# A change to a kernel

A Trainium2 kernel in raw Bass. Each change is traced through the code before it is run; then its result is given, and at the end why.

## The inputs

From the reference program:

~~~python
D_MODEL = 1024
BATCH = 1
SEQ = 256
DEPTH = 2
GRID_W = 64
CTX_LEN = 256
EPS = 1e-6
N_MOD = 6
HEAD_DIM = 64
N_Q_HEADS = 8
N_KV_HEADS = 2
Q_PER_KV = N_Q_HEADS // N_KV_HEADS
WINDOW = 128
ATTN_BLOCK = 128
BAND = 3 * ATTN_BLOCK
ROPE_BASE = 10000.0
FNET_GROUPS = 4
FNET_GROUP_DIM = 128
FNET_WIDTH = FNET_GROUPS * FNET_GROUP_DIM
HYENA_WIDTH = 512
HYENA_ORDER = 2
SHORT_CONV = 3
FILTER_EMB = 33
FILTER_BANDS = (FILTER_EMB - 1) // 2
FILTER_HIDDEN = 64
DECAY_TARGET = 1e-2
FAST_DECAY_PCT = 0.3
SLOW_DECAY_PCT = 1.5
ATTN_WIDTH = N_Q_HEADS * HEAD_DIM
KV_WIDTH = N_KV_HEADS * HEAD_DIM
N_BRANCHES = 3
Q_OFF = 0
K_OFF = Q_OFF + ATTN_WIDTH
V_OFF = K_OFF + KV_WIDTH
F_OFF = V_OFF + KV_WIDTH
H_OFF = F_OFF + FNET_WIDTH
G_OFF = H_OFF + (HYENA_ORDER + 1) * HYENA_WIDTH
IN_WIDTH = G_OFF + N_BRANCHES * D_MODEL
N_EXPERTS = 16
N_GROUPS = 4
EXPERTS_PER_GROUP = N_EXPERTS // N_GROUPS
TOP_K = 2
EXPERT_FF = 1024
EXPERT_BLOCK = 128
~~~

The reference program's inputs, by name, type and shape:

~~~text
x: float32 [1, 256, 1024]
c: float32 [1, 1024]
ctx: float32 [1, 256, 1024]
c_ctx: float32 [1024]
w_mod: float32 [2, 1024, 6144]
b_mod: float32 [2, 6144]
norm_mix: float32 [2, 1024]
norm_ffn: float32 [2, 1024]
w_in: float32 [2, 1024, 5888]
attn_sink: float32 [2, 8]
conv_w: float32 [2, 3, 1536]
conv_b: float32 [2, 1536]
filt_w1: float32 [2, 33, 64]
filt_b1: float32 [2, 64]
filt_freq: float32 [2, 64]
filt_w2: float32 [2, 64, 64]
filt_b2: float32 [2, 64]
filt_w3: float32 [2, 64, 2048]
hyena_bias: float32 [2, 2, 512]
w_branch_attn: float32 [2, 512, 1024]
w_branch_fnet: float32 [2, 512, 1024]
w_branch_hyena: float32 [2, 512, 1024]
w_out: float32 [2, 1024, 1024]
w_router: float32 [1024, 16]
b_router: float32 [16]
w_exp_gate: float32 [2, 16, 1024, 1024]
w_exp_up: float32 [2, 16, 1024, 1024]
w_exp_down: float32 [2, 16, 1024, 1024]
norm_final: float32 [1024]
~~~

## The kernel

This version passes the check below. Parts that the changes do not touch are left out, as marked.

~~~python
from contextlib import ExitStack
import concourse.bass as bass
from concourse import mybir
F32 = mybir.dt.float32
F32R = mybir.dt.float32r
I32 = mybir.dt.int32
ALU = mybir.AluOpType
ACT = mybir.ActivationFunctionType
AX = mybir.AxisListType
P = 128
D = 1024
KB = D // P
SEQ = 256
DEPTH = 2
# ... lines 15 to 26 left out
W_OFF = {"q": 0, "kv": 512, "f": 768, "v": 1280, "x1": 1792, "x2": 2304, "ga": 2816, "gf": 3840, "gh": 4864}
# ... lines 28 to 41 left out
def tokens_of(l):
    return [0, 1, 2, 3] if l < DEPTH - 1 else [0, 1]
def plan_jobs(l):
    T = tokens_of(l)
    S = list(range(len(T) // 2))
    out = []
    def job(who, *name):
        out.append((name, who))
    for tb in range(4):
# ... lines 51 to 53 left out
        for tb in T:
            job("act", "in", l, c, tb)
    for tb in T:
        job("dve", "in", l, "q", tb)
    for tb in range(4):
        job("dve", "in", l, "kv", tb)
    for tb in T:
        job("act", "in", l, "f", tb)
    for tb in range(4):
        job("act", "kT", l, tb)
    for tb in T:
# ... lines 65 to 89 left out
    for tb in T:
# ... lines 91 to 98 left out
    for tb in T:
        for half in range(2):
            job("dve", "mT", l, tb, half)
    for n in range(2):
        for tb in T:
            job("dve", "o", l, n, tb)
    for tb in T:
        for half in range(2):
            job("act", "hT", l, 1, tb, half)
    for tb in T:
        job("act", "r", l, tb)
    job("dve", "cnt", l)
    return out
def filter_jobs(l, g):
# ... lines 113 to 125 stand in the diff
        jobs += [(n, "dve") for n in ([(kind, l, i)] if kind == "mod" else filter_jobs(l, i))]
    for l in range(DEPTH):
        jobs += plan_jobs(l)
    order = [n for n, _ in jobs]
    taker = dict(jobs)
    DONE = {n: i + 1 for i, n in enumerate(order)}
    TAKEN, seen = {}, {"act": 0, "dve": 0}
    for n in order:
        seen[taker[n]] += 1
        TAKEN[n] = seen[taker[n]]
    def w_in(l, name, n, cols):
        o = W_OFF[name] + n * CH
        return A["w_in"][l, :, o:o + cols].rearrange("(k p) n -> p k n", p=P)
    mix = []
    for l in range(DEPTH):
        for c in range(12):
            mix.append((("mod", l, c), A["w_mod"][l, :, c * CH:(c + 1) * CH].rearrange("(k p) n -> p k n", p=P),
                        ("mod", l, c)))
    layer_start = []
    for l in range(DEPTH):
        layer_start.append(len(mix))
        last = tokens_of(l)[-1]
        for c in ("v", "x1", "x2", "q", "kv", "f"):
            mix.append((("in", l, c), w_in(l, c, 0, 256 if c == "kv" else CH), ("in", l, c, 3 if c == "kv" else last)))
        for br, (g, wb) in enumerate((("ga", "w_branch_attn"), ("gf", "w_branch_fnet"), ("gh", "w_branch_hyena"))):
            mix.append((("g", l, br, 0), w_in(l, g, 0, CH), ("g", l, br, 0, last)))
            mix.append((("g", l, br, 1), w_in(l, g, 1, CH), ("g", l, br, 1, last)))
            mix.append((("b", l, br), A[wb][l].rearrange("(k p) n -> p k n", p=P), ("b", l, br, 1, last)))
        for n in range(2):
            mix.append((("o", l, n), A["w_out"][l, :, n * CH:(n + 1) * CH].rearrange("(k p) n -> p k n", p=P),
                        ("o", l, n, last)))
    slot_at, loads, base_loads, n_mix = {}, [0] * N_RAW, [], 0
    for l in range(DEPTH):
        until = layer_start[l + 1] if l + 1 < DEPTH else len(mix)
        for key, _, _ in mix[n_mix:until]:
            s = n_mix % 2 if key[0] == "mod" else (n_mix - layer_start[l]) % 2
# ... lines 162 to 165 left out
        base_loads.append(list(loads))
        loads = [x + PER_LAYER // N_RAW for x in loads]
    SPLIT = [(key, last) for key, _, last in mix if key[0] in ("mod", "in", "g", "o")]
    SPLIT_NO = {key: i for i, (key, _) in enumerate(SPLIT)}
    ctx = ExitStack()
    with ctx:
        def sb(name, shape, dt=F32):
            return ctx.enter_context(nc.sbuf_tensor(name, shape, dt))
        def sem(name):
            return ctx.enter_context(nc.semaphore(name))
# ... lines 176 to 221 left out
        A_bc = work[:, 0:2048].rearrange("p (s n) -> p s n", s=2)
        B_bc = work[:, 2048:4096].rearrange("p (s n) -> p s n", s=2)
        G_bc = work[:, 4096:6144].rearrange("p (s n) -> p s n", s=2)
        hrow = work[:, 6144:8192].rearrange("p (i n) -> p i n", i=2)
# ... lines 226 to 237 left out
        got_a = lent(0, 4096).rearrange("p (i n) -> p i n", i=4)
# ... lines 239 to 277 left out
        sink = sb("sink", [P, DEPTH, NH])
        fcol = sb("fcol", [64, DEPTH, 3])
        stat = sb("stat", [P, 5, 4])
# ... lines 281 to 284 left out
        w_tok = sb("w_tok", [P, 2, 4])
# ... lines 286 to 293 left out
        spec_dram = nc.dram_tensor("spec_dram", (DEPTH, P, 2 * 5 * HY), F32, kind="Internal").ap()
        x_dram = nc.dram_tensor("x_dram", (P * 2, D), F32, kind="Internal").ap()
        mod_dram = nc.dram_tensor("mod_dram", (DEPTH, 2, 6, D), F32, kind="Internal").ap()
        hp_dram = nc.dram_tensor("hp_dram", (DEPTH * 2, SEQ + 2, 3 * HY), F32, kind="Internal").ap()
        ys_dram = nc.dram_tensor("ys_dram", (P * NE, D), F32, kind="Internal").ap()
        ys_over = [nc.dram_tensor(f"ys_over{l}", (P * NE * OVER_BLOCKS[l], D), F32, kind="Internal").ap()
                   for l in range(DEPTH)]
        h2_of = [nc.dram_tensor(f"h2_dram{l}", (P * len(tokens_of(l)), D), F32, kind="Internal").ap() for l in range(DEPTH)]
        row_tok_of = [nc.dram_tensor(f"row_tok{l}", (P * ROWS_PER_PART, 1), I32, kind="Internal").ap()
                      for l in range(DEPTH)]
        slot_loaded = [sem(f"slot_loaded{i}") for i in range(6)]
        const_loaded = sem("const_loaded")
        small_loaded = sem("small_loaded")
        c_loaded = sem("c_loaded")
        c_ready = sem("c_ready")
        c_low = sem("c_low")
        mm_done = sem("mm_done")
        act_took = sem("act_took")
        dve_took = sem("dve_took")
        dve_step = sem("dve_step")
        act_step = sem("act_step")
        mod_stored = sem("mod_stored")
        zero_ready = sem("zero_ready")
# ... lines 317 to 322 stand in the diff
        filt_loaded = sem("filt_loaded")
        four_loaded = sem("four_loaded")
        bias_loaded = sem("bias_loaded")
        sin_in = sem("sin_in")
        spec_stored = sem("spec_stored")
        spec_loaded = sem("spec_loaded")
        x_loaded = sem("x_loaded")
        x_stored = sem("x_stored")
        split_hi = sem("split_hi")
        split_lo = sem("split_lo")
        split_used = sem("split_used")
        hT_high = sem("hT_high")
        mT_high = sem("mT_high")
        sin_out = sem("sin_out")
# ... lines 337 to 369 left out
        got_loaded = [sem(f"got_loaded{i}") for i in range(4)]
        got_ready = sem("got_ready")
        combined = sem("combined")
# ... lines 373 to 375 left out
        over = [{n: sem(f"over{l}_{n}") for n in ("w", "idx", "xs", "xt", "xe", "gu", "s", "h", "ht", "he", "d", "ys",
                                                  "st", "got", "pace")} for l in range(DEPTH)]
        ctx.enter_context(nc.allow_non_contiguous_dma(reason="small vectors laid along the partitions"))
        block = ctx.enter_context(nc.Block())
        T_BEFORE = [0, 4]
# ... lines 381 to 415 left out
        def _(sp):
# ... lines 417 to 420 left out
            def conv_loads(l, c):
                T = tokens_of(l)
                i = 3 * T_BEFORE[l] + c * len(T)
# ... lines 424 to 427 left out
                elif l == 0:
                    sp.wait_ge(mod_stored, 16 * DEPTH)
# ... lines 430 to 442 left out
            for l in range(DEPTH):
                until = layer_start[l + 1] if l + 1 < DEPTH else len(mix)
                while n < until:
# ... lines 446 to 462 left out
                    if key[0] == "in" and key[2] in ("x2", "q", "kv"):
                        conv_loads(key[1], ("x2", "q", "kv").index(key[2]))
# ... lines 465 to 488 left out
                with sp.If(busiest > P):
                    sp.wait_ge(w_used, (l + 1) * PER_LAYER)
                    def load_all(e, done):
                        if done is not None:
                            sp.wait_ge(o["d"], done)
                        for c, (name, half) in enumerate(EXPERT_CHUNKS):
# ... lines 495 to 509 left out
        def _(pool):
            def rows_of(l, j):
                return mod_dram[l, :, j, :].partition_broadcast(P)
# ... lines 513 to 524 left out
                pool.dma_start(dst, src).then_inc(small_loaded, 16)
            pool.dma_start(fcol[:, :, 1], A["filt_freq"].rearrange("l h -> h l")).then_inc(filt_loaded, 16)
            pool.dma_start(fcol[:, :, 2], A["filt_b2"].rearrange("l h -> h l")).then_inc(filt_loaded, 16)
            pool.memset(zeros, 0.0).then_inc(zero_ready, 1)
            pool.memset(zero_i, 0).then_inc(zero_ready, 1)
            pool.wait_ge(zero_ready, 2)
            for r in (0, SEQ + 1):
                pool.dma_start(hp_dram[:, r, :], zeros).then_inc(zero_stored, 16)
            for l in range(DEPTH):
                pool.dma_start(row_tok_of[l].rearrange("(p m) o -> p (m o)", p=P), zero_i).then_inc(zero_stored, 16)
            pool.wait_ge(zero_stored, 16 * 4)
            for l in range(DEPTH):
                if l > 0:
                    pool.wait_ge(dve_took, TAKEN[("f3", l - 1, 1, 1, 1)])
# ... lines 539 to 544 stand in the diff
                                   spectra[:, o, :, :].rearrange("p b n -> p (b n)")).then_inc(spec_stored, 16)
                if l == DEPTH - 1:
                    pool.dma_start(x[:, 0:2, :], A["x"][0].rearrange("(t p) n -> p t n", p=P)).then_inc(x_loaded, 16)
                    pool.dma_start(x[:, 2:4, :], A["ctx"][0].rearrange("(t p) n -> p t n", p=P)).then_inc(x_loaded, 16)
# ... lines 549 to 557 stand in the diff
                if l > 0:
                    pool.dma_start(B_bc, rows_of(l, 0)).then_inc(ab_loaded, 16)
                    pool.dma_start(A_bc, rows_of(l, 1)).then_inc(ab_loaded, 16)
                pool.wait_ge(conv_done, 3 * (T_BEFORE[l] + len(T)))
                pool.dma_start(four, A["k_four"]).then_inc(four_loaded, 16)
                pool.dma_start(spectra.rearrange("p o b n -> p (o b n)"), spec_dram[l]).then_inc(spec_loaded, 16)
                pool.wait_ge(mm_done, DONE[("fy", l, len(T) // 2 - 1, 3)])
                pool.dma_start(hy_bias, A["hyena_bias"][l].partition_broadcast(P)).then_inc(bias_loaded, 16)
                pool.wait_ge(y_ready, 2 * (T_BEFORE[l] + len(T)))
                pool.dma_start(G_bc, rows_of(l, 2)).then_inc(g_loaded, 16)
                pool.wait_ge(mm_done, DONE[("c", l, 1, len(T) // 2 - 1, 1)])
                pool.dma_start(B_bc, rows_of(l, 3)).then_inc(ab_loaded, 16)
                pool.dma_start(A_bc, rows_of(l, 4)).then_inc(ab_loaded, 16)
                pool.wait_ge(mm_done, DONE[("g", l, 2, 1, T[-1])])
                x_src = A["x"][0] if l == 0 else x_dram
                pool.dma_start(x[:, 0:2, :], x_src.rearrange("(t p) n -> p t n", p=P)).then_inc(x_loaded, 16)
                if len(T) > 2:
                    pool.dma_start(x[:, 2:4, :], A["ctx"][0].rearrange("(t p) n -> p t n", p=P)).then_inc(x_loaded, 16)
                pool.wait_ge(dve_took, TAKEN[("o", l, 1, T[-1])])
                pool.dma_start(G_bc, rows_of(l, 5)).then_inc(g_loaded, 16)
                for k, tb in enumerate(T):
                    pool.wait_ge(rows_ready, ROWS_AT[l, 1] + k + 1)
                    pool.dma_start(h2_of[l][tb * P:(tb + 1) * P, :], hrow[:, k % 2, :]).then_inc(h2_stored[k % 2], 16)
# ... lines 581 to 585 left out
                pool.wait_ge(scattered, 16 * 2 * (T_BEFORE[l] + len(T)))
# ... lines 587 to 591 left out
                for b in range(2):
                    pool.wait_ge(h2_stored[b], 16 * (T_BEFORE[l] + len(T)) // 2)
# ... lines 594 to 628 left out
                for k, tb in enumerate(T):
                    for i2, got in ((0, got_a), (1, got_b)):
                        pool.indirect_dma_start(got[:, k, :], None, ys_dram[:, :],
                                                bass.IndirectOffsetOnAxis(ap=idx_tok[:, i2, tb:tb + 1], axis=0),
                                                bounds_check=P * NE - 1, oob_is_err=False).then_inc(got_loaded[k], 16)
                with pool.If(busiest > P):
                    for k, tb in enumerate(T):
                        pool.wait_ge(got_loaded[k], 32 * (l + 1))
                        for i2, got in ((0, got_a), (1, got_b)):
# ... lines 638 to 641 left out
                nc.gpsimd.tensor_tensor(pace, pace, pace, ALU.subtract).then_inc(got_ready, 1)
                pool.wait_ge(got_ready, l + 1)
                if l + 1 < DEPTH:
                    for tb in range(2):
                        pool.wait_ge(combined, tb + 1)
                        pool.dma_start(x_dram[tb * P:(tb + 1) * P, :], x[:, tb, :]).then_inc(x_stored, 16)
                    pool.wait_ge(x_stored, 32)
            pool.dma_start(final_w, A["norm_final"].partition_broadcast(P)).then_inc(final_loaded, 16)
            pool.wait_ge(final_loaded, 16)
        @block.scalar
        def _(act):
            took = [0]
            def take(name):
                assert taker[name] == "act" and TAKEN[name] == took[0] + 1, name
                took[0] += 1
                act.wait_ge(mm_done, DONE[name])
                return bank[(DONE[name] - 1) % 8]
            act.dma_start(c_raw[:, :, 0], A["c"].rearrange("o (k p) -> p (o k)", p=P)).then_inc(c_loaded, 16)
            act.dma_start(c_raw[:, :, 1], A["c_ctx"].rearrange("(k p) -> p k", p=P)).then_inc(c_loaded, 16)
            act.wait_ge(c_loaded, 32)
# ... lines 662 to 667 stand in the diff
            def split_high(key):
                c = SPLIT_NO[key]
                s, v = slot_at[key]
                for q in range(4):
                    act.wait_ge(slot_loaded[2 * s + q // 2], v)
                    if c:
                        if q < 3:
                            act.wait_ge(split_used, 3 * (c - 1) + q + 1)
                        else:
                            act.wait_ge(mm_done, DONE[SPLIT[c - 1][1]])
                    cols, n = quarter(key, q)
                    nc.scalar.activation(m_hi[:, q, 0:n], ring[:, cols], ACT.Copy).then_inc(split_hi, 1)
                    yield
            def high_parts(l, tb, half, name, out_sem):
                act.wait_ge(mm_done, DONE[name])
                b = bank[(DONE[name] - 1) % 8]
                nc.scalar.activation(hT_hi[:, 4 * half:4 * half + 4, tb * P:(tb + 1) * P],
                                     b[:, :].rearrange("p (k n) -> p k n", k=4), ACT.Copy).then_inc(out_sem, 1)
            def transposed(l, ph, tbs):
                for tb in tbs:
                    for half in range(2):
                        b = take(("hT", l, ph, tb, half))
                        nc.scalar.activation(hT[:, 4 * half:4 * half + 4, tb * P:(tb + 1) * P],
                                             b[:, :].rearrange("p (k n) -> p k n", k=4), ACT.Copy)\
                            .then_inc(act_took, 1)
            def filter_step(l, g):
                if g < 2:
                    act.wait_ge(sin_in, 2 * l + g + 1)
                    nc.scalar.activation(hid[0:64, 2 + g, :], hid[0:64, 0, :], ACT.Sin).then_inc(sin_out, 1)
                if g in (2, 4):
                    o = g // 4
                    if o:
                        act.wait_ge(mm_done, DONE[("fn", l, 0)])
                    for d in range(2):
                        for tt in range(2):
                            act.wait_ge(dve_took, TAKEN[("f3", l, o, d, tt)])
                            nc.scalar.activation(filt_abs[:, d, tt, :], filt[:, d, tt, :], ACT.Abs).then_inc(abs_ready, 1)
            for _ in split_high(("mod", 0, 0)):
                pass
            for kind, l, i in OPENING:
                if kind == "filter":
                    filter_step(l, i)
                elif (l, i) == (DEPTH - 1, 11):
                    root(0, 4)
# ... lines 712 to 723 stand in the diff
                        high_parts(l, tb, half, ("hT", l, 0, tb, half), hT_high)
                i = 3 * T_BEFORE[l]
                for c, name in enumerate(("v", "x1", "x2")):
                    ahead = split_high(("in", l, ("x1", "x2", "q")[c]))
                    for _ in range(3):
                        next(ahead)
                    for k, tb in enumerate(T):
                        if k == len(T) // 2:
                            next(ahead)
                        b = take(("in", l, name, tb))
                        if i >= 2:
                            act.wait_ge(hp_stored[i % 2], 16 * (i // 2))
                        nc.scalar.activation(hstage[:, i % 2, :], b[:, :], ACT.Copy).then_inc(act_took, 1)
                        act.wait_ge(act_took, took[0])
# ... lines 738 to 741 left out
                for name in ("kv", "f"):
                    for _ in split_high(("in", l, name)):
                        pass
                ahead = split_high(("g", l, 0, 0))
                for _ in range(3):
                    next(ahead)
                for k, tb in enumerate(T):
                    if k == len(T) // 2:
                        next(ahead)
                    b = take(("in", l, "f", tb))
                    nc.scalar.activation(frow[:, tb, :], b[:, :], ACT.Copy).then_inc(act_took, 1)
                for tb in range(4):
                    b = take(("kT", l, tb))
                    nc.scalar.activation(kT[:, tb * P:(tb + 1) * P], b[:, 0:P], ACT.Copy).then_inc(act_took, 1)
                for tb in T:
                    b = take(("qT", l, tb))
                    nc.scalar.activation(qT[:, :, tb * P:(tb + 1) * P], b[:, :].rearrange("p (j n) -> p j n", j=4),
                                         ACT.Copy).then_inc(act_took, 1)
                for s in range(len(T) // 2):
                    for g in range(5):
                        if g < 4:
                            b = take(("fp", l, s, g))
                            nc.scalar.activation(pq[:, g % 2, :], b[:, :], ACT.Copy).then_inc(act_took, 1)
                        if g > 0:
                            b = take(("fy", l, s, g - 1))
                            nc.scalar.activation(yfT[:, g - 1, s * SEQ:(s + 1) * SEQ], b[:, 0:SEQ], ACT.Copy)\
                                .then_inc(act_took, 1)
                heads = [(tb, h) for tb in T for h in range(NH)]
                hb = 8 * T_BEFORE[l]
                for i in range(len(heads) + 3):
                    if i < len(heads):
# ... lines 773 to 778 left out
                        if h == 0 and k >= 2:
                            act.wait_ge(ya_ready, T_BEFORE[l] + k - 1)
                        nc.scalar.activation(P_buf[:, i % 2, 0:nk], S_buf[:, i % 2, 0:nk], ACT.Exp,
                                             bias=att[:, k % 2, 1, h:h + 1], accum_out=att[:, k % 2, 2, h:h + 1]).then_inc(exp_done, 1)
                        if h == NH - 1:
                            act.wait_ge(sink_in, T_BEFORE[l] + i // NH + 1)
                            nc.scalar.activation(att[:, k % 2, 4, :], att[:, k % 2, 3, :], ACT.Exp).then_inc(sink_exp, 1)
                    if 2 <= i < len(heads) + 2:
# ... lines 787 to 789 left out
                        nc.scalar.activation(PT[:, i % 2, 0:nk, :], b[:, 0:nk * P].rearrange("p (k n) -> p k n", k=nk),
                                             ACT.Copy).then_inc(act_took, 1)
                    if i >= 3 and heads[i - 3][1] == NH - 1 and heads[i - 3][0] > 0:
                        tb = heads[i - 3][0] - 1
                        b = take(("yaT", l, tb))
                        nc.scalar.activation(yaT[:, :, tb * P:(tb + 1) * P], b[:, :].rearrange("p (j n) -> p j n", j=4),
                                             ACT.Copy).then_inc(act_took, 1)
                b = take(("yaT", l, T[-1]))
                nc.scalar.activation(yaT[:, :, T[-1] * P:(T[-1] + 1) * P], b[:, :].rearrange("p (j n) -> p j n", j=4),
                                     ACT.Copy).then_inc(act_took, 1)
                for tb in T:
                    b = take(("yhT", l, tb))
                    nc.scalar.activation(yhT[:, :, tb * P:(tb + 1) * P], b[:, :].rearrange("p (j n) -> p j n", j=4),
                                         ACT.Copy).then_inc(act_took, 1)
                for br in range(3):
                    for n in range(2):
                        if n == 0:
                            for _ in split_high(("g", l, br, 1)):
                                pass
                        if br and n == 0:
                            act.wait_ge(dve_took, TAKEN[("b", l, br - 1, 1, T[-1])])
                        for tb in T:
                            b = take(("g", l, br, n, tb))
                            nc.scalar.activation(gate_buf[:, tb, n * CH:(n + 1) * CH], b[:, :], ACT.Sigmoid)\
                                .then_inc(act_took, 1)
                    for _ in split_high(("g", l, br + 1, 0) if br < 2 else ("o", l, 0)):
                        pass
                for tb in T:
                    for half in range(2):
# ... lines 819 to 824 stand in the diff
                    b = take(("r", l, tb))
                    nc.scalar.activation(rt[:, 0, tb * NE:(tb + 1) * NE], b[:, 0:NE], ACT.Sigmoid).then_inc(act_took, 1)
                loaded = base_loads[l]
                Wb = l * PER_LAYER
                def high(e, p):
                    pos = position(e, p)
                    i = pos % N_RAW
                    if isinstance(e, int):
                        n = ready_at(e, p) - 1
                        act.wait_ge(slot_loaded[i], 16 * (loaded[i] + n // N_RAW + 1))
                    else:
                        act.wait_ge(slot_loaded[i], e * 32 + 16 * (loaded[i] + (p - 4 - i) // N_RAW + 1))
                    if isinstance(e, int) and ready_at(e, p) <= N_SPLIT:
                        act.wait_ge(dve_took, TAKEN[("o", l, 1, T[-1])])
                    else:
                        act.wait_ge(w_used, ready_at(e, p) + (Wb - N_SPLIT))
                    nc.scalar.activation(w_hi[:, pos % N_SPLIT, :], raw(i), ACT.Copy).then_inc(hi_done, 1)
                def take_xs(e, par):
                    for half in range(2):
                        act.wait_ge(xt_mm, e * 2 + (2 * Lb + half + 1))
                        nc.scalar.activation(xsT_hi[:, par, 4 * half:4 * half + 4, :],
                                             bank[2 + half][:, :].rearrange("p (k n) -> p k n", k=4), ACT.Copy)\
# ... lines 847 to 853 left out
                def expert(e, par):
                    for p in range(turns(e)):
# ... lines 856 to 861 left out
                        if p == min(9, turns(e) - 1):
                            for half in range(2):
                                act.wait_ge(ht_mm, e * 2 + (2 * Lb + half + 1))
                                nc.scalar.activation(hexpT_hi[:, par, 4 * half:4 * half + 4, :],
                                                     bank[6 + half][:, :].rearrange("p (k n) -> p k n", k=4), ACT.Copy)\
# ... lines 867 to 889 left out
                with act.If(busiest > P):
                    with act.Fori(0, OVER_BLOCKS[l] * NE) as k:
                        act.wait_ge(o["xt"], k + 1)
                        for half in range(2):
                            t = nc.scalar.activation(over_xT[:, 4 * half:4 * half + 4, :],
                                                     bank[2 + half][:, :].rearrange("p (k n) -> p k n", k=4), ACT.Copy)
                        t.then_inc(o["xe"], 1)
                        act.wait_ge(o["gu"], k + 1)
                        for n in range(2):
                            t = nc.scalar.activation(silu[:, n, :], bank[2 + 2 * n][:, :], ACT.Silu)
                        t.then_inc(o["s"], 1)
                        act.wait_ge(o["ht"], k + 1)
                        for half in range(2):
                            t = nc.scalar.activation(over_hT[:, 4 * half:4 * half + 4, :],
                                                     bank[6 + half][:, :].rearrange("p (k n) -> p k n", k=4), ACT.Copy)
                        t.then_inc(o["he"], 1)
                    act.wait_ge(o["d"], OVER_BLOCKS[l] * NE)
                if l + 1 < DEPTH:
# ... lines 908 to 913 stand in the diff
            steps = [0]
            took = [0]
            def link(ins):
                steps[0] += 1
                ins.then_inc(dve_step, 1)
                dve.wait_ge(dve_step, steps[0])
            def take(name):
                assert taker[name] == "dve" and TAKEN[name] == took[0] + 1, name
                took[0] += 1
                dve.wait_ge(mm_done, DONE[name])
                return bank[(DONE[name] - 1) % 8]
            def TT(o, a, b, op):
                return nc.vector.tensor_tensor(o, a, b, op)
            dve.wait_ge(c_ready, 2)
            TT(c_lo[:, :, :], c_act[:, :, :], c_hi[:, :, :].bitcast(F32), ALU.subtract).then_inc(c_low, 1)
            def modulation(l, c):
                take_row = take(("mod", l, c))
# ... lines 931 to 975 left out
                    b = take(("fk", l, o, k))
                    TT(spectra[:, o, k, :], b[:, :], rnorm, ALU.mult).then_inc(dve_took, 1)
                    dve.wait_ge(dve_took, took[0])
            def filter_step(l, g):
                if g < 2:
                    hidden_layer(l, g)
                elif g == 2:
                    taps(l, 0)
                elif g in (3, 5):
                    tap_norm(l, g // 4)
                elif g == 4:
                    tap_spectra(l, 0)
                    taps(l, 1)
                else:
# ... lines 990 to 998 stand in the diff
                link(nc.vector.reciprocal(stat[:, 3, 0:nt], stat[:, 2, 0:nt]))
                link(TT(stat[:, 4, 0:nt], stat[:, 3, 0:nt], stat[:, 3, 0:nt], ALU.mult))
                link(TT(stat[:, 4, 0:nt], stat[:, 4, 0:nt], stat[:, 1, 0:nt], ALU.mult))
                link(nc.vector.tensor_scalar(stat[:, 4, 0:nt], stat[:, 4, 0:nt], -0.5, 1.5, ALU.mult, ALU.add))
                link(TT(stat[:, 3, 0:nt], stat[:, 3, 0:nt], stat[:, 4, 0:nt], ALU.mult))
            def split_low(key):
                for q in range(4):
                    dve.wait_ge(split_hi, 4 * SPLIT_NO[key] + q + 1)
                    cols, n = quarter(key, q)
                    TT(m_lo[:, cols], ring[:, cols], m_hi[:, q, 0:n].bitcast(F32), ALU.subtract).then_inc(split_lo, 1)
                    yield
            for _ in split_low(("mod", 0, 0)):
                pass
            dve.wait_ge(small_loaded, N_SMALL)
            for kind, l, i in OPENING:
# ... lines 1014 to 1027 stand in the diff
                dve.wait_ge(in_sem, v)
                TT(lo[:, tb, 4 * half:4 * half + 4, :], b[:, :].rearrange("p (k n) -> p k n", k=4),
                   hT_hi[:, 4 * half:4 * half + 4, tb * P:(tb + 1) * P].bitcast(F32), ALU.subtract).then_inc(dve_took, 1)
            def low_rows(l, tb):
                if l and tb < 2:
                    dve.wait_ge(x_stored, 16 * (tb + 1))
                for half in range(2):
                    low_parts(l, tb, half, ("hT", l, 0, tb, half), hT_lo, hT_high, 8 * l + 2 * tb + half + 1)
            def norm(l, p, tbs):
                ph = 2 * l + p
                if ph:
                    inverse_rms(ph, tbs)
                dve.wait_ge(ab_loaded, 32 * (ph + 1))
                for k, tb in enumerate(tbs):
                    if k >= 2:
                        dve.wait_ge(mm_done, DONE[("hT", l, p, tbs[k - 2], 1)])
                        if p == 1:
                            dve.wait_ge(h2_stored[k % 2], 16 * (T_BEFORE[l] // 2 + k // 2))
# ... lines 1046 to 1051 stand in the diff
                    low_rows(l, 2)
                    low_rows(l, 3)
            def rotate(src, tb, nh, j, dst):
                w = nh * HD
                cos = rope[:, tb, 2 * j, :].unsqueeze(1).broadcast_to([P, nh, HD])
                sin = rope[:, tb, 2 * j + 1, :].rearrange("p (a b i) -> p a b i", a=2, b=2)
                t0 = rope_tmp[:, 0, 0:w].rearrange("p (h d) -> p h d", h=nh)
                t1 = rope_tmp[:, 1, 0:w].rearrange("p (h a b i) -> p h a b i", h=nh, a=2, b=2)
                s5 = src.rearrange("p (h a b i) -> p h a b i", h=nh, a=2, b=2)
                TT(t0, src.rearrange("p (h d) -> p h d", h=nh), cos, ALU.mult).then_inc(dve_step, 1)
                for b in range(2):
                    TT(t1[:, :, :, b, :], s5[:, :, :, 1 - b, :],
                       sin[:, :, b, :].unsqueeze(1).broadcast_to([P, nh, 2, 16]), ALU.mult).then_inc(dve_step, 1)
                steps[0] += 3
# ... lines 1066 to 1072 left out
            for l in range(DEPTH):
                T = tokens_of(l)
                nt = len(T)
                def convolve(c, key):
                    i = 3 * T_BEFORE[l] + c * nt
                    low = split_low(key)
                    dve.wait_ge(convw_loaded, 32 * (3 * l + c + 1))
                    for tb in T:
# ... lines 1081 to 1088 left out
                        for _ in range(4 // nt):
# ... lines 1090 to 1093 left out
                for _ in split_low(("in", l, "x1")):
                    pass
# ... lines 1096 to 1098 left out
                low = split_low(("in", l, "f"))
                for k, tb in enumerate(T):
# ... lines 1101 to 1111 left out
                    for _ in range(4 // nt):
# ... lines 1113 to 1123 left out
                for _ in split_low(("g", l, 0, 0)):
                    pass
                heads = [(tb, h) for tb in T for h in range(NH)]
                hb = NH * T_BEFORE[l]
                dve.wait_ge(mm_done, DONE[("fy", l, nt // 2 - 1, 3)])
                def finish_block(tb, i):
                    n = T_BEFORE[l] + i
# ... lines 1131 to 1166 left out
                for o in range(2):
                    for s in range(nt // 2):
                        for half in range(2):
# ... lines 1170 to 1184 left out
                            dve.wait_ge(spec_ready, 2 * (o * (nt // 2) + s) + half + 1 + 2 * T_BEFORE[l])
                    for s in range(nt // 2):
# ... lines 1187 to 1194 left out
                        dve.wait_ge(y_ready, 2 * T_BEFORE[l] + o * nt + 2 * (s + 1))
                for br in range(3):
                    for _ in split_low(("g", l, br, 1)):
                        pass
                    for n in range(2):
                        if n:
                            for _ in split_low(("g", l, br + 1, 0) if br < 2 else ("o", l, 0)):
                                pass
                        for tb in T:
                            b = take(("b", l, br, n, tb))
                            g = ("g", l, br, n, tb)
                            dve.wait_ge(act_took, TAKEN[g])
# ... lines 1207 to 1217 left out
                            else:
                                ins.then_inc(merged_ready, 1)
                                dve.wait_ge(merged_ready, 2 * T_BEFORE[l] + n * nt + T.index(tb) + 1)
                for tb in T:
                    for half in range(2):
                        low_parts(l, tb, half, ("mT", l, tb, half), mT_lo, mT_high, 2 * T_BEFORE[l] + 2 * tb + half + 1)
                for _ in split_low(("o", l, 1)):
                    pass
                dve.wait_ge(g_loaded, 16 * (2 * l + 1))
                dve.wait_ge(x_loaded, (64, 80)[l])
# ... lines 1228 to 1236 left out
                dve.wait_ge(act_took, TAKEN[("r", l, T[-1])])
# ... lines 1238 to 1300 left out
                link(nc.vector.tensor_reduce(w_tok[:, 0, 0:nt], r16(13), AX.X, ALU.add))
                link(nc.vector.tensor_reduce(w_tok[:, 1, 0:nt], r16(14), AX.X, ALU.add))
# ... lines 1303 to 1378 left out
                    dve.wait_ge(ys_stored[0], 8 * (Lb + NE))
                    with dve.Fori(0, OVER_BLOCKS[l] * NE) as k:
                        dve.wait_ge(o["s"], k + 1)
                        for n in range(2):
                            t = TT(hexp[:, n, :], bank[3 + 2 * n][:, :], silu[:, n, :], ALU.mult)
                        t.then_inc(o["h"], 1)
                        dve.wait_ge(o["d"], k + 1)
                        for n in range(2):
                            t = nc.vector.tensor_copy(ys[:, 0, n * CH:(n + 1) * CH], bank[n][:, :])
                        t.then_inc(o["ys"], 1)
                if l + 1 < DEPTH:
                    for _ in split_low(("in", l + 1, "v")):
                        pass
                dve.wait_ge(g_loaded, 16 * (2 * l + 2))
# ... lines 1393 to 1400 stand in the diff
                    TT(x[:, tb, :], x[:, tb, :], gb, ALU.add).then_inc(combined, 1)
                    dve.wait_ge(combined, T_BEFORE[l] + k + 1)
            inverse_rms(4, [0, 1])
            dve.wait_ge(final_loaded, 16)
            for tb in range(2):
                nc.vector.scalar_tensor_tensor(out=final_rows[:, tb, :], in0=x[:, tb, :], scalar=stat[:, 3, tb:tb + 1],
                                               in1=final_w, op0=ALU.mult, op1=ALU.mult).then_inc(final_ready, 1)
        @block.tensor
        def _(pe):
            at = [0]
            def begin(*name):
                i = at[0]
                assert order[i] == name, (order[i], name)
                if i >= 8:
                    old = order[i - 8]
                    pe.wait_ge(act_took if taker[old] == "act" else dve_took, TAKEN[old])
# ... lines 1417 to 1430 left out
            def modulation(l, c):
                key = ("mod", l, c)
                b = begin(*key)
                for q in range(4):
                    pe.wait_ge(split_lo, 4 * SPLIT_NO[key] + q + 1)
                    at, _ = quarter(key, q)
# ... lines 1437 to 1459 left out
            def tap_spectra(l, o):
                pe.wait_ge(pm_ready, 2 * l + o + 1)
                for k, (blk, sign) in enumerate(((FR0, 0), (FR1, 0), (FIZ, 1), (FI1, 1), (FRN, 0))):
# ... lines 1463 to 1486 left out
            for kind, l, i in OPENING:
                modulation(l, i) if kind == "mod" else filter_step(l, i)
            pe.wait_ge(small_loaded, N_SMALL)
            for l in range(DEPTH):
# ... lines 1491 to 1493 left out
                def turn_rows(p, tbs):
                    for k, tb in enumerate(tbs):
                        pe.wait_ge(rows_ready, ROWS_AT[l, p] + k + 1)
                        for half in range(2):
                            b = begin("hT", l, p, tb, half)
                            turn(b, hrow[:, k % 2, half * 512:(half + 1) * 512], 4).then_inc(mm_done, 1)
# ... lines 1500 to 1514 left out
                def project(key, names, tbs, lo=hT_lo, ready=None):
                    n0 = 4 * SPLIT_NO[key]
                    if ready is None:
                        banks = [begin(*n) for n in names]
                        for q in range(4):
                            pe.wait_ge(split_lo, n0 + q + 1)
                            for b, tb in zip(banks, tbs):
                                part_products(b, lo, tb, key, q, tb == tbs[-1])
                        return
                    for name, tb in zip(names, tbs):
                        pe.wait_ge(dve_took, TAKEN[ready(tb)])
                        b = begin(*name)
                        for q in range(4):
                            pe.wait_ge(split_lo, n0 + q + 1)
                            part_products(b, lo, tb, key, q, tb == tbs[-1])
                turn_rows(0, range(4))
                for c in ("v", "x1", "x2", "q", "kv", "f"):
                    tbs = range(4) if c == "kv" else T
                    if c == "x1":
                        pe.wait_ge(dve_took, TAKEN[("hT", l, 0, 3, 1)])
                    project(("in", l, c), [("in", l, c, tb) for tb in tbs], tbs,
                            ready=(lambda tb: ("hT", l, 0, tb, 1)) if c == "v" else None)
                for tb in range(4):
                    pe.wait_ge(dve_took, TAKEN[("in", l, "kv", tb)])
                    b = begin("kT", l, tb)
                    turn(b, krow[:, tb, :], 1).then_inc(mm_done, 1)
                for tb in T:
                    pe.wait_ge(dve_took, TAKEN[("in", l, "q", tb)])
# ... lines 1543 to 1545 left out
                pe.wait_ge(act_took, TAKEN[("in", l, "f", T[-1])])
                for s in range(nt // 2):
                    for g in range(5):
# ... lines 1549 to 1554 left out
                        if g > 0:
                            pe.wait_ge(act_took, TAKEN[("fp", l, s, g - 1)])
# ... lines 1557 to 1562 left out
                hb = NH * T_BEFORE[l]
                pe.wait_ge(act_took, TAKEN[("qT", l, T[-1])])
                def turn_ya(k):
                    pe.wait_ge(ya_ready, T_BEFORE[l] + k + 1)
                    b = begin("yaT", l, T[k])
                    turn(b, ya[:, k % 2, :], 4).then_inc(mm_done, 1)
                for i in range(len(heads) + 3):
# ... lines 1570 to 1581 left out
                    if i >= 3:
# ... lines 1583 to 1585 left out
                        pe.wait_ge(act_took, TAKEN[("pt", l, tb, h)])
                        b = begin("pv", l, tb, h)
                        for n, k in enumerate(kb):
# ... lines 1589 to 1594 left out
                pe.wait_ge(conv_done, 3 * (T_BEFORE[l] + nt))
                for o in range(2):
                    for s in range(nt // 2):
                        if o:
                            pe.wait_ge(y_ready, 2 * T_BEFORE[l] + 2 * (s + 1))
# ... lines 1600 to 1604 left out
                    for s in range(nt // 2):
                        pe.wait_ge(spec_ready, 2 * T_BEFORE[l] + 2 * (o * (nt // 2) + s + 1))
# ... lines 1607 to 1611 left out
                for k, tb in enumerate(T):
                    pe.wait_ge(y_ready, 2 * T_BEFORE[l] + nt + k + 1)
                    b = begin("yhT", l, tb)
                    turn(b, z[:, tb, 0, :], 4).then_inc(mm_done, 1)
                pe.wait_ge(act_took, TAKEN[("yhT", l, T[-1])])
# ... lines 1617 to 1628 left out
                for k, tb in enumerate(T):
                    pe.wait_ge(merged_ready, 2 * T_BEFORE[l] + nt + k + 1)
# ... lines 1631 to 1633 left out
                for n in range(2):
                    project(("o", l, n), [("o", l, n, tb) for tb in T], T, lo=mT_lo,
                            ready=(lambda tb: ("mT", l, tb, 1)) if n == 0 else None)
                turn_rows(1, T)
                for tb in T:
                    pe.wait_ge(act_took, TAKEN[("hT", l, 1, tb, 1)])
# ... lines 1640 to 1652 left out
                pe.wait_ge(act_took, TAKEN[("r", l, T[-1])])
                pe.wait_ge(dve_took, TAKEN[("cnt", l)])
# ... lines 1655 to 1749 left out
def _constants():
# ... lines 1751 to 1792 left out
    scale = 1.0 / math.sqrt(256 * 128)
# ... lines 1794 to 1796 left out
    four[:, 1024:1152], four[:, 1152:1280] = np.cos(ad) * scale, -np.sin(ad) * scale
# ... lines 1798 to 1829 left out
~~~

## The check

Each version is built for the chip and then run in the instruction-level simulator with its race detector on. The run must end, and the outputs must be finite and agree with the reference within bounds. A version can fail by a data race, a semaphore race, a deadlock, NaN or inf, wrong values, a read of memory that it has not written, or a refusal by the build. The simulator fills memory that was never written with NaN and refuses most reads of bytes that still belong to an earlier tile.

## Change 1, to the kernel above

~~~diff
--- before.py
+++ after.py
@@ -113,13 +113,13 @@
     taps = [[("f3", l, o, d, tt) for d in range(2) for tt in range(2)] for o in range(2)]
     spec = [[("fk", l, o, b) for b in range(5)] for o in range(2)]
     return [[("fl", l, 1)], [("fl", l, 2)], taps[0], [("fn", l, 0)], spec[0] + taps[1], [("fn", l, 1)], spec[1]][g]
-FILTER_AFTER = [1, 2, 3, 5, 6, 8, 9]
+FILTER_AFTER = [[1, 2, 3, 5, 6, 8, 9], [2, 3, 4, 5, 6, 7, 8]]
 OPENING = []
 for _l in range(DEPTH):
     for _c in range(12):
         OPENING.append(("mod", _l, _c))
-        if _c in FILTER_AFTER:
-            OPENING.append(("filter", _l, FILTER_AFTER.index(_c)))
+        if _c in FILTER_AFTER[_l]:
+            OPENING.append(("filter", _l, FILTER_AFTER[_l].index(_c)))
 def hybrid_kernel(nc, A, out):
     jobs = []
     for kind, l, i in OPENING:
@@ -317,6 +317,8 @@
         zero_stored = sem("zero_stored")
         ab_loaded = sem("ab_loaded")
         g_loaded = sem("g_loaded")
+        squared = sem("squared")
+        scaled = sem("scaled")
         var_ready = sem("var_ready")
         root_ready = sem("root_ready")
         rows_ready = sem("rows_ready")
@@ -539,6 +541,9 @@
                 for dst, src in ((w1, A["filt_w1"][l]), (w2, A["filt_w2"][l]), (w3, A["filt_w3"][l]),
                                  (feats, A["k_feats"]), (decay, A["k_decay"].rearrange("p (i n) -> p i n", i=3))):
                     pool.dma_start(dst, src).then_inc(filt_loaded, 16)
+                if l == 1:
+                    pool.dma_start(B_bc, rows_of(0, 0)).then_inc(ab_loaded, 16)
+                    pool.dma_start(A_bc, rows_of(0, 1)).then_inc(ab_loaded, 16)
                 for o in range(2):
                     pool.wait_ge(dve_took, TAKEN[("fk", l, o, 4)])
                     pool.dma_start(spec_dram[l, :, o * 5 * HY:(o + 1) * 5 * HY],
@@ -549,9 +554,6 @@
                 pool.wait_ge(dve_took, TAKEN[("mod", l, 11)])
                 pool.dma_start(mod_dram[l].rearrange("s j n -> s (j n)"), mod_rows[l]).then_inc(mod_stored, 16)
                 pool.wait_ge(mod_stored, 16 * (l + 1))
-                if l == 0:
-                    pool.dma_start(B_bc, rows_of(0, 0)).then_inc(ab_loaded, 16)
-                    pool.dma_start(A_bc, rows_of(0, 1)).then_inc(ab_loaded, 16)
             for l in range(DEPTH):
                 T = tokens_of(l)
                 Lb = NE * l
@@ -662,6 +664,14 @@
             nc.scalar.activation(c_act[:, :, :], c_raw[:, :, :], ACT.Silu).then_inc(c_ready, 1)
             act.wait_ge(c_ready, 1)
             nc.scalar.activation(c_hi[:, :, :], c_act[:, :, :], ACT.Copy).then_inc(c_ready, 1)
+            SQUARES = [0, 4, 8, 12, 14]
+            def squares(ph, tbs, ready):
+                for k, tb in enumerate(tbs):
+                    ready(k)
+                    if k >= 2:
+                        act.wait_ge(squared, SQUARES[ph] + k - 1)
+                    nc.scalar.activation(hrow[:, k % 2, :], x[:, tb, :], ACT.Square,
+                                         accum_out=stat[:, 0, k:k + 1]).then_inc(squared, 1)
             def root(ph, nt):
                 act.wait_ge(var_ready, ph + 1)
                 nc.scalar.activation(stat[:, 2, 0:nt], stat[:, 1, 0:nt], ACT.Sqrt).then_inc(root_ready, 1)
@@ -712,12 +722,15 @@
                     for _ in split_high(("in", 0, "v")):
                         pass
                 else:
+                    if (l, i) == (DEPTH - 1, 10):
+                        squares(0, range(4), lambda k: act.wait_ge(x_loaded, 32))
                     for _ in split_high(("mod", l, i + 1) if i < 11 else ("mod", l + 1, 0)):
                         pass
             for l in range(DEPTH):
                 T = tokens_of(l)
                 Lb = NE * l
                 if l:
+                    squares(2 * l, range(4), lambda k: act.wait_ge(combined, T_BEFORE[l - 1] + k + 1))
                     root(2 * l, 4)
                 for tb in range(4):
                     for half in range(2):
@@ -819,6 +832,7 @@
                         high_parts(l, tb, half, ("mT", l, tb, half), mT_high)
                 for _ in split_high(("o", l, 1)):
                     pass
+                squares(2 * l + 1, T, lambda k: act.wait_ge(dve_took, TAKEN[("o", l, 1, T[k])]))
                 root(2 * l + 1, len(T))
                 transposed(l, 1, T)
                 for tb in T:
@@ -908,6 +922,12 @@
                     act.wait_ge(lo_done, (l + 1) * PER_LAYER)
                     for _ in split_high(("in", l + 1, "v")):
                         pass
+                act.wait_ge(got_ready, l + 1)
+                for k, tb in enumerate(T):
+                    act.wait_ge(got_loaded[k], 32 * (l + 1))
+                    nc.scalar.activation(got_a[:, k, :], got_a[:, k, :], ACT.Copy, scale=w_tok[:, 0, k:k + 1])\
+                        .then_inc(scaled, 1)
+            squares(4, range(2), lambda k: act.wait_ge(combined, T_BEFORE[1] + k + 1))
             root(4, 2)
         @block.vector
         def _(dve):
@@ -990,9 +1010,7 @@
                     tap_spectra(l, 1)
             def inverse_rms(ph, tbs):
                 nt = len(tbs)
-                for k, tb in enumerate(tbs):
-                    link(nc.vector.tensor_tensor_reduce(hrow[:, k % 2, :], x[:, tb, :], x[:, tb, :], 1.0, 0.0,
-                                                        ALU.mult, ALU.add, stat[:, 0, k:k + 1]))
+                dve.wait_ge(squared, [4, 8, 12, 14, 16][ph])
                 nc.vector.tensor_scalar(stat[:, 1, 0:nt], stat[:, 0, 0:nt], 1.0 / D, EPS, ALU.mult, ALU.add)\
                     .then_inc(var_ready, 1)
                 dve.wait_ge(root_ready, ph + 1)
@@ -1014,14 +1032,11 @@
                 if kind == "filter":
                     filter_step(l, i)
                     continue
-                if (l, i) == (DEPTH - 1, 11):
-                    dve.wait_ge(x_loaded, 32)
+                if (l, i) != (DEPTH - 1, 11):
+                    for _ in split_low(("mod", l, i + 1) if i < 11 else ("mod", l + 1, 0)):
+                        pass
+                else:
                     inverse_rms(0, range(4))
-                    ahead = ("in", 0, "v")
-                else:
-                    ahead = ("mod", l, i + 1) if i < 11 else ("mod", l + 1, 0)
-                for _ in split_low(ahead):
-                    pass
                 modulation(l, i)
             def low_parts(l, tb, half, name, lo, in_sem, v):
                 b = take(name)
@@ -1046,6 +1061,9 @@
                     link(nc.vector.scalar_tensor_tensor(out=hrow[:, k % 2, :], in0=x[:, tb, :], scalar=stat[:, 3, k:k + 1],
                                                         in1=A_bc[:, tb // 2, :], op0=ALU.mult, op1=ALU.mult))
                     TT(hrow[:, k % 2, :], hrow[:, k % 2, :], B_bc[:, tb // 2, :], ALU.add).then_inc(rows_ready, 1)
+                    if ph == 0 and k == 1:
+                        for _ in split_low(("in", 0, "v")):
+                            pass
                     if p == 0 and k >= 2:
                         low_rows(l, tbs[k - 2])
                 if p == 0:
@@ -1393,8 +1411,8 @@
                 dve.wait_ge(got_ready, l + 1)
                 for k, tb in enumerate(T):
                     dve.wait_ge(got_loaded[k], 32 * (l + 1))
+                    dve.wait_ge(scaled, T_BEFORE[l] + k + 1)
                     ga, gb = got_a[:, k, :], got_b[:, k, :]
-                    link(nc.vector.tensor_scalar(ga, ga, w_tok[:, 0, k:k + 1], None, ALU.mult))
                     link(nc.vector.scalar_tensor_tensor(out=gb, in0=gb, scalar=w_tok[:, 1, k:k + 1], in1=ga,
                                                         op0=ALU.mult, op1=ALU.add))
                     link(TT(gb, gb, G_bc[:, tb // 2, :], ALU.mult))
~~~

### Trace

1. Diff, hunk by hunk.
- `FILTER_AFTER` becomes one list per layer; layer 1's filter steps follow mods 2 to 8. It alters `order`, `DONE`, `TAKEN` and the banks.
- Two semaphores, `squared` and `scaled`.
- Pool: the first `B_bc`/`A_bc` loads move from the end of layer 0's pass to layer 1's pass, after the filter loads.
- Scalar: `squares` writes `hrow[:, k % 2, :]` and `stat[:, 0, k:k+1]`, reads `x`. Calls at opening (1,10) and for phases 1, 2, 3, 4.
- Scalar: `got_a` is scaled in place by `w_tok[:, 0, k:k+1]`, counted on `scaled`.
- Vector: `inverse_rms` drops its reduces and waits on `squared`; the `x_loaded` wait goes; `split_low(("in", 0, "v"))` moves into `norm`; the combine drops its own scaling.

2. Filter order. Layer 1 places steps 0..6 after mods 2,3,4,5,6,7,8. All engines take the order from `OPENING`, so `begin` and `take` asserts see the same list. Can a step block? Take step 2, after mod 4. Scalar reaches it after `split_high(("mod",1,5))`, whose last quarter waits for mod (1,4). Vector did `split_low` for (1,5) before taking mod (1,4), then runs `taps`. Scalar waits on `dve_took` of `f3`, which vector reaches without needing scalar's next split. Step 4 after mod 6 has the same shape. No cycle is visible; the interiors of `taps` and `tap_norm` are left out.

3. A/B loads. `rows_of(0, j)` reads `mod_dram[0]`. Pool's layer 0 pass ends with `pool.wait_ge(mod_stored, 16 * (l + 1))`, that is 16, before layer 1's pass issues the loads. The destinations were already being filled while layer 1's filter ran, and now are filled no earlier on pool's queue. Both loads give `ab_loaded` = 32, and `norm` waits 32 * 1 for phase 0. Later loads keep the totals.

4. First `squares`, at (1,10), `ready` waits `x_loaded` 32. Could `hrow` still be filter scratch then? Pool issues both `x` loads only after `pool.wait_ge(dve_took, TAKEN[("fk", l, o, 4)])` for o = 1 of layer 1. So 32 implies that vector has finished every layer 1 filter output, and tensor and scalar before it. The old reduces wrote `hrow` behind the same `x_loaded` value, with mod (1,11) still open. The extra window covers mods 9 and 10, which use the same `modulation` code as mod 11.
Does the wait block anything? Scalar has done `split_high` through (1,10). Vector needs (1,9) before taking mod 8 and filter 6, so `x_loaded` arrives.

5. `squared` counts by hand. Phase 0: base 0, four increments, k = 2 waits 1, k = 3 waits 2, vector waits 4. Phase 1: base 4, total 8. Phase 2: base 8, `range(4)`, total 12. Phase 3: base 12, two blocks, total 14. Phase 4: base 14, total 16. The list `[4, 8, 12, 14, 16]` agrees. Only scalar increments the semaphore.
For k = 2 the earlier write of slot 0 is waited for. Across phases, `root(ph)` waits `var_ready`, incremented by vector's read of `stat[:, 0]`; that read waited for all squares. This closes both the overwrite of row 0 and the old slot writes.

6. Opening (1,11). Vector no longer waits for `x_loaded` itself. Its later reads of `x` follow `squared` >= 4, and scalar waited for the DMA before those increments, so the chain holds. Scalar does `split_high(("mod",1,11))` at (1,10), then `root(0, 4)`. That split waits for mod (1,10), whose low parts vector made at (1,9). Vector waits at (1,11) for `root_ready`, having already made low parts for (1,11). Tensor needs nothing further from it. The wait closes.

7. Moved `split_low(("in",0,"v"))`. In `norm(0,0)`, trips k = 0 and 1 give `rows_ready` 1 and 2, then the split runs once because `ph == 0 and k == 1`. It needs scalar's high parts, made at (1,11) after `root` and after mod (1,11)'s product. Tensor makes hT for blocks 0 and 1 meanwhile; k = 2 waits for the second half of block 0. Tensor reaches `project` for "v" after all four `turn_rows`, and its `split_lo` thresholds are met by then. The split precedes the x1 split, so the order on `split_lo` is unchanged.

8. Phases 1 and 3: `squares` waits `dve_took` at `TAKEN[("o", l, 1, T[k])]`, then reads `x[:, tb, :]`. Does that increment come from the instruction that completes `x`? If it sat on the product read out of PSUM, with the add into `x` behind it, the read would race. A second question is whether the product's temporary lies in `hrow`, since block 0 may be squared while vector handles block 1. The deciding lines 1228 to 1236 are left out. The printed lines give no failure: pool uses the same mark before refilling `G_bc`, which fits either form. This stays open.
Old `hrow` readers are gone by then: for the preceding norm, scalar waited `mm_done` for every hT in `high_parts`.

9. Phase 2: `squares` waits `combined` k + 1 (base 0). The add carrying `.then_inc(combined, 1)` is the last writer of `x[:, tb, :]`, so the read is sound. `hrow` was read by the h2 DMAs and transposes; pool waits `h2_stored` before its later gathers, and combine follows `got_ready`. Vector still works on blocks 2 and 3 in `got_a`, `got_b` and `G_bc` while `hrow` is written. `G_bc` is work columns 4096 to 6143 and `hrow` 6144 to 8191, disjoint. `got_a` is `lent(0, 4096)`; what `lent` and `got_b` cover is left out, so an overlap cannot be excluded. Phase 4 waits 5 and 6, which are the combined values of layer 1.

10. Scaling. For layer 0, k = 0..3 give `scaled` 1..4; for layer 1, 5 and 6. Vector waits `T_BEFORE[l] + k + 1`: 1..4, then 5, 6. Scalar waits `got_ready` and `got_loaded[k]` at 32 then 64, the same as vector. `w_tok` was written in `link`ed steps before the experts, whose later results scalar has waited for. Block index k equals tb for both token lists. Next-layer splits come before the scaling on scalar and before the combine on vector, so no cycle appears.

11. Operands. A Copy with a [P, 1] scale is within the ACTIVATE form `func(scale * in + bias)` of the Trainium skill's page "ScalarE: Activation LUTs", which also gives an accumulator output. Square is listed there. `exp_done`'s activation already passes an `accum_out` that nothing clears in the printed lines. All operands are F32 in SBUF. Finite sums in another order stay near the old values.

12. Weighing. Every count, every opening wait and every printed ordering closes. The riskiest new access is scalar's read of `x` and write of `hrow` in phases 1 and 3, closed by `dve_took` at `("o", l, 1, T[k])` provided that mark is on the final add. The second is `hrow` beside the running combine. If either fails, a data race would be met first. The forecast is a pass.

Verdict before the run: it passes the check (chance of passing: 69 in 100).

### Result

The version passed the check.

## Why change 1 passed

A near version deadlocked:

~~~text
DeadlockException: Deadlock detected!
simulate(): machine quiescent with 46 timeline(s) still parked — deadlock:
  core 0 I-163: parked on SemWait { wait: SyncWait { sync_type: semaphore, id: 136, ant_name: Some("split_used"), wait_mode: sem_ge_imm, wait_value: Some(71), wait_reg: None }, receive_overhead_ns: 0 }
  core 0 I-1694: parked on SemWait { wait: SyncWait { sync_type: semaphore, id: 123, ant_name: Some("var_ready"), wait_mode: sem_ge_imm, wait_value: Some(1), wait_reg: None }, receive_overhead_ns: 8 }
[cut]
~~~

From that version to this one:

~~~diff
--- before.py
+++ after.py
@@ -719,4 +719,5 @@
                     filter_step(l, i)
                 elif (l, i) == (DEPTH - 1, 11):
+                    root(0, 4)
                     for _ in split_high(("in", 0, "v")):
                         pass
@@ -724,5 +725,4 @@
                     if (l, i) == (DEPTH - 1, 10):
                         squares(0, range(4), lambda k: act.wait_ge(x_loaded, 32))
-                        root(0, 4)
                     for _ in split_high(("mod", l, i + 1) if i < 11 else ("mod", l + 1, 0)):
                         pass
@@ -1036,4 +1036,6 @@
                     for _ in split_low(("mod", l, i + 1) if i < 11 else ("mod", l + 1, 0)):
                         pass
+                else:
+                    inverse_rms(0, range(4))
                 modulation(l, i)
             def low_parts(l, tb, half, name, lo, in_sem, v):
@@ -1049,5 +1051,6 @@
             def norm(l, p, tbs):
                 ph = 2 * l + p
-                inverse_rms(ph, tbs)
+                if ph:
+                    inverse_rms(ph, tbs)
                 dve.wait_ge(ab_loaded, 32 * (ph + 1))
                 for k, tb in enumerate(tbs):
~~~

The place most easily broken is the opening. There scalar's `root(0, 4)` and vector's `inverse_rms(0, range(4))` meet while tensor still needs the parts of mod (1,11). The queues run in order, so each half of the exchange must be reachable without the other queue's later work.

In the near version scalar ran `root(0, 4)` right after `squares` at (1,10), ahead of `split_high(("mod", 1, 11))`. Vector raised `var_ready` only from `norm`, after the opening. Before that, at (1,10), it had to run `split_low(("mod", 1, 11))`, which waits for `split_hi` from the blocked scalar queue. The message shows `var_ready` parked at 1. `split_used` is parked at 71 = 3 * 23 + 2. That is the second quarter of split 23, mod (1,11), so this is likely a loader waiting to refill that slot.

Here scalar makes the high parts of (1,11) at (1,10) and calls `root(0, 4)` only at (1,11). Vector runs `split_low` for (1,11) at its own (1,10), and at (1,11) calls `inverse_rms(0, range(4))` before `modulation(l, i)`. It waits for `squared` >= 4, already issued at (1,10), then raises `var_ready` to 1. Tensor needs neither root nor variance to finish mod (1,11), so scalar's `mm_done` wait in the next split is met. The rule comes from the code and is confirmed by the message.

The trace in hindsight. The forecast was right. Step 6 decided it: it follows scalar's split of (1,11) ahead of `root(0, 4)` and finds vector with those low parts already made, which is exactly what the near version lacked. Step 12 ranks other accesses as riskier, but its reasons do not replace step 6. 

Steps 8 and 9 left doubts resting on lines left out: which instruction carries the mark of `("o", l, 1, T[k])`, and whether `got_b` or the `lent` area touches `hrow`. The pass with the race detector on shows no race there in the simulator; the chip was not run.

To carry over. When one half of a scalar and vector exchange moves within an unrolled pipeline, list both queues around it and check that no half that waits for the other stands before a split that the other queue must consume to reach its own half.
